# A change to a kernel

A Trainium2 kernel in raw Bass. Each change is traced through the code before it is run; then its result is given, and at the end why.

## The inputs

From the reference program:

~~~python
D_MODEL = 1024
BATCH = 1
SEQ = 512
DEPTH = 2
GRID_W = 64
CTX_LEN = 256
HEAD_DIM = 64
QBLK = 128
ROPE_THETA = 10000.0
EPS = 1e-6
NEG_INF = -1e30
A_HEADS = 8
A_KV_HEADS = 2
B_HEADS = 8
B_KV_HEADS = 2
B_WINDOW = 128
AB_SIZES = (A_HEADS * HEAD_DIM, A_KV_HEADS * HEAD_DIM, A_KV_HEADS * HEAD_DIM,
            B_HEADS * HEAD_DIM, B_KV_HEADS * HEAD_DIM, B_KV_HEADS * HEAD_DIM)
AB_HEADS = (A_HEADS, A_KV_HEADS, A_KV_HEADS, B_HEADS, B_KV_HEADS, B_KV_HEADS)
AB_SPLITS = (512, 640, 768, 1280, 1408)
AB_IN = 1536
AB_OUT = (A_HEADS + B_HEADS) * HEAD_DIM
C_HEADS = 8
C_V_DIM = 2 * HEAD_DIM
C_QK_WIDTH = C_HEADS * 2 * HEAD_DIM
C_IN = 2 * C_QK_WIDTH + C_HEADS * C_V_DIM
C_OUT = C_HEADS * C_V_DIM
N_EXPERTS = 64
TOP_K = 8
N_GROUPS = 8
TOPK_GROUPS = 4
EXPERT_HIDDEN = 256
SHARED_HIDDEN = 256
ROUTED_SCALE = 2.5
EBLK = 128
N_EVEN = (DEPTH + 1) // 2
N_ODD = DEPTH // 2
kernel_name = "hybrid_dit_gqa_window_diffattn_moe"
_drawn_inputs = setup_inputs
def setup_inputs(seed: int = 0) -> dict:
    key = jax.random.key(seed)
    ks = jax.random.split(key, 26)
    f32 = jnp.float32
    def nrm(k, shape, fan_in, gain=1.0):
        return jax.random.normal(k, shape, f32) * (gain * fan_in ** -0.5)
    def gain(k, shape):
        return 1.0 + 0.05 * jax.random.normal(k, shape, f32)
    return {
        "x": jax.random.normal(ks[0], (BATCH, SEQ, D_MODEL), f32),
        "c": jax.random.normal(ks[1], (BATCH, D_MODEL), f32),
        "ctx": jax.random.normal(ks[2], (BATCH, CTX_LEN, D_MODEL), f32),
        "c_ctx": jax.random.normal(ks[3], (D_MODEL,), f32),
        "ada_w": nrm(ks[4], (DEPTH, D_MODEL, 6 * D_MODEL), D_MODEL, 0.5),
        "ada_b": 0.02 * jax.random.normal(ks[5], (DEPTH, 6 * D_MODEL), f32),
        "norm_g": gain(ks[6], (DEPTH, 4, D_MODEL)),
        "ab_w_in": nrm(ks[7], (N_EVEN, D_MODEL, AB_IN), D_MODEL),
        "ab_w_out": nrm(ks[8], (N_EVEN, AB_OUT, D_MODEL), AB_OUT),
        "a_q_norm": gain(ks[9], (N_EVEN, HEAD_DIM)),
        "a_k_norm": gain(ks[10], (N_EVEN, HEAD_DIM)),
        "b_sink": 0.5 * jax.random.normal(ks[11], (N_EVEN, B_HEADS), f32),
        "c_w_in": nrm(ks[12], (N_ODD, D_MODEL, C_IN), D_MODEL),
        "c_w_out": nrm(ks[13], (N_ODD, C_OUT, D_MODEL), C_OUT),
        "c_lambda": 0.1 * jax.random.normal(ks[14], (N_ODD, 4, HEAD_DIM), f32),
        "c_subln_g": gain(ks[15], (N_ODD, C_V_DIM)),
        "router_w": nrm(ks[16], (DEPTH, D_MODEL, N_EXPERTS), D_MODEL),
        "router_bias": 0.01 * jax.random.normal(ks[17], (DEPTH, N_EXPERTS), f32),
        "exp_w1": nrm(ks[18], (DEPTH, N_EXPERTS, D_MODEL, EXPERT_HIDDEN), D_MODEL),
        "exp_w3": nrm(ks[19], (DEPTH, N_EXPERTS, D_MODEL, EXPERT_HIDDEN), D_MODEL),
        "exp_w2": nrm(ks[20], (DEPTH, N_EXPERTS, EXPERT_HIDDEN, D_MODEL), EXPERT_HIDDEN),
        "sh_w1": nrm(ks[21], (DEPTH, D_MODEL, SHARED_HIDDEN), D_MODEL),
        "sh_w3": nrm(ks[22], (DEPTH, D_MODEL, SHARED_HIDDEN), D_MODEL),
        "sh_w2": nrm(ks[23], (DEPTH, SHARED_HIDDEN, D_MODEL), SHARED_HIDDEN),
    }
def setup_inputs(seed=0):
    import zlib
    import numpy as np
    out = dict(_drawn_inputs(seed))
    spreads = {}
    factors = {'a_q_norm': 2.878, 'a_k_norm': 3.099, 'b_sink': 8.0}
    for name, (base, spread) in spreads.items():
        noise = np.random.default_rng([zlib.crc32(name.encode()), seed]).standard_normal(out[name].shape)
        drawn = base * np.exp(spread * noise) if base else spread * noise
        out[name] = __import__('jax').numpy.asarray(drawn.astype(out[name].dtype))
    for name, factor in factors.items():
        out[name] = (out[name] * factor).astype(out[name].dtype)
    return out
~~~

## The kernel

This version passes the check below. Parts that the changes do not touch are left out, as marked.

~~~python
import itertools
import math
from contextlib import ExitStack
import numpy as np
import concourse.bass as bass
from concourse import mybir
F32 = mybir.dt.float32
F32R = mybir.dt.float32r
BF16 = mybir.dt.bfloat16
I32 = mybir.dt.int32
U32 = mybir.dt.uint32
ALU = mybir.AluOpType
ACT = mybir.ActivationFunctionType
AX = mybir.AxisListType
P = 128
D = 1024
KD = D // P
SEQ, CTX = 512, 256
NTOK = SEQ + CTX
NT, CT = NTOK // P, CTX // P
DEPTH = 2
HD = 64
# ... lines 23 to 29 left out
E, TOPK, NG, TOPG = 64, 8, 8, 4
EG = E // NG
F = 256
KF = F // P
ROUTED_SCALE = 2.5
ROWS = TOPK + 1
RING = 3
LN_EXP = "natural_log_exp_and_others"
LAM_INIT = 0.8 - 0.6 * math.exp(-0.3)
# ... lines 39 to 45 stand in the diff
def host_constants():
    p = np.arange(P)
    row = np.arange(SEQ)
    inv = (np.float32(THETA) ** (-np.arange(HD // 4, dtype=np.float32) / np.float32(HD // 4))).astype(np.float32)
# ... lines 50 to 58 left out
    before = (p[:, None] < p[None, :]).astype(np.float32)
# ... lines 60 to 63 left out
    slots = np.broadcast_to(np.arange(P * (KMAX + 1), dtype=np.float32)[None], (P, P * (KMAX + 1)))
# ... lines 65 to 70 left out
def column(ap, k):
# ... lines 72 to 77 left out
    def sem(name):
        used.append(nc.alloc_semaphore(name=f"{phase}_{name}"))
        return used[-1]
# ... lines 81 to 98 left out
def project(nc, s, a, l, qt, kt, v):
# ... lines 100 to 111 left out
    def pieces_beside(n):
        every = len(rest) * KD
# ... lines 114 to 117 left out
    with ExitStack() as ctx:
        sb = lambda n, sh, dt=F32: ctx.enter_context(nc.sbuf_tensor(f"{n}_{l}", sh, dt))
        sem = phase_semaphores(nc, ctx, f"project{l}")
        ps = lambda n, w: ctx.enter_context(nc.psum_tensor(f"{n}_{l}", [P, w], F32))
# ... lines 122 to 149 left out
        hrow_ready, t_mm = sem("hrow_ready"), sem("t_mm")
# ... lines 151 to 156 left out
        HT = s.ho[:].rearrange("p (k n) -> p k n", k=KD)
        normed = [i for i, (c, t) in enumerate(items) if chunks[c]["norm"]]
        @block.sync
        def _(sp):
# ... lines 161 to 168 left out
            for c, ch in enumerate(chunks):
# ... lines 170 to 177 left out
                at = 0
# ... lines 179 to 216 left out
        def _(dve):
# ... lines 218 to 280 left out
            def head_part(n, t, src, dst, heads, gain):
                flat = src
                if gain is not None:
# ... lines 284 to 293 left out
                    flat = nv
# ... lines 295 to 422 left out
        def _(pe):
# ... lines 424 to 431 left out
            def modulation(q):
# ... lines 433 to 436 left out
                for j in range(4):
                    mm = nc.tensor.matmul(psT[n % 2][32 * j:32 * (j + 1), 0:512], s.silu[:, k, :], lead[:, q % 3, j * 512:(j + 1) * 512],
# ... lines 439 to 451 left out
            def first_piece(k):
                pe.wait_ge(first_in[k % SPOTS], 16 * (k // SPOTS + 1))
                place = spot[k % SPOTS].rearrange("p (v n h j) -> p v h n j", v=2, h=2, j=KH)
                for j in range(4):
                    mm = nc.tensor.matmul(psQ[1][32 * j:32 * (j + 1), :], s.silu[:, k, :], place[:, j // 2, j % 2, :, :],
# ... lines 457 to 472 left out
            for n, (c, t) in enumerate(items):
# ... lines 474 to 478 left out
                for k in range(KD):
                    mm = nc.tensor.matmul(psP[n % 2][:], HT[:, k, t * P:(t + 1) * P], s.ring[:, c % RING, k * 512:(k + 1) * 512],
# ... lines 481 to 493 left out
def renew(nc, s, a, l, qt, kt, v):
# ... lines 495 to 508 left out
    with ExitStack() as ctx:
        sb = lambda n, sh, dt=F32: ctx.enter_context(nc.sbuf_tensor(f"{n}_{l}", sh, dt))
        sem = phase_semaphores(nc, ctx, f"renew{l}")
        ps = lambda n, w: ctx.enter_context(nc.psum_tensor(f"{n}_{l}", [P, w], F32))
# ... lines 513 to 530 left out
        hrow_ready, t_mm, ht_ready = sem("hrow_ready"), sem("t_mm"), sem("ht_ready")
# ... lines 532 to 534 left out
        HT = s.ho[:].rearrange("p (k n) -> p k n", k=KD)
# ... lines 536 to 758 left out
def attend_ab(nc, s, a, qt, kt, v):
# ... lines 760 to 770 left out
    J = AH // GROUPS_KV
# ... lines 772 to 786 left out
    with ExitStack() as ctx:
        sb = lambda n, sh, dt=F32: ctx.enter_context(nc.sbuf_tensor(n, sh, dt))
        sem = phase_semaphores(nc, ctx, "attend_ab")
        ps = lambda n, w: ctx.enter_context(nc.psum_tensor(n, [P, w], F32))
# ... lines 791 to 823 left out
        def _(pe):
            def scores(p):
# ... lines 826 to 828 left out
                for i, (at, k0, w) in enumerate(runs):
                    for g in range(GROUPS_KV):
                        if p >= 1 and i == 0:
                            pe.wait_ge(top_ready, 2 * (p - 1) + g + 1)
                        mm = nc.tensor.matmul(psS[g][:, at * P:(at + w) * P], qt[g * HD:(g + 1) * HD, kind * J + j, t * P:(t + 1) * P],
# ... lines 834 to 853 left out
            def values(n, part):
# ... lines 855 to 860 left out
                for i in parts(n)[part]:
                    for g in range(GROUPS_KV):
                        mm = nc.tensor.matmul(psO[g * HD:(g + 1) * HD, :], v[:, keys[i][0], kind * P + g * HD:kind * P + (g + 1) * HD],
# ... lines 864 to 881 left out
        def _(dve):
# ... lines 883 to 894 left out
            def highest(p, g):
                n, j = pairs[p]
                t, kind, keys = groups[n]
                w, at = len(keys) * P, edge(n) * P
# ... lines 899 to 992 left out
def attend_c(nc, s, a, qt, kt, v):
    units = [(t, h) for t in range(SEQ // P) for h in range(CH)]
    n_units = len(units)
    NK = NT * P
    with ExitStack() as ctx:
        sb = lambda n, sh, dt=F32: ctx.enter_context(nc.sbuf_tensor(n, sh, dt))
        sem = phase_semaphores(nc, ctx, "attend_c")
        ps = lambda n, w: ctx.enter_context(nc.psum_tensor(n, [P, w], F32))
# ... lines 1001 to 1005 left out
        flat = sb("c_flat", [P, NK])
# ... lines 1007 to 1033 left out
        def _(pe):
            def scores(u):
                t, h = units[u]
                for lo, hi in ((0, 512), (512, NK)):
                    for m in range(2):
                        if u >= 1 and lo == 0:
                            pe.wait_ge(top_ready, 2 * (u - 1) + m + 1)
                        mm = nc.tensor.matmul(psS[m][:, lo:hi], qt[m * HD:(m + 1) * HD, h, t * P:(t + 1) * P],
# ... lines 1042 to 1044 left out
            def turn(u):
# ... lines 1046 to 1048 left out
                for i in range(NT):
                    at = bank_place(i, NT)
                    tr = nc.tensor.transpose(psT[:, at:at + P], dif[:, i * P:(i + 1) * P], s.ident[:])
                tr.then_inc(t_mm, 1)
            def values(u):
# ... lines 1054 to 1057 left out
                for i in range(NT):
                    mm = nc.tensor.matmul(psO[u % 2][:, 0:P], probT[u % 2][:, i * P:(i + 1) * P], v[:, i, h * P:(h + 1) * P],
# ... lines 1060 to 1167 left out
def settle(nc, s, a, l, tiles, r):
    n_t = len(tiles)
    T = n_t * P
    HB = 3
# ... lines 1172 to 1182 left out
    with ExitStack() as ctx:
        sb = lambda n, sh, dt=F32: ctx.enter_context(nc.sbuf_tensor(f"{n}_{l}", sh, dt))
        sem = phase_semaphores(nc, ctx, f"settle{l}")
        ps = lambda n, w: ctx.enter_context(nc.psum_tensor(f"{n}_{l}", [P, w], F32))
# ... lines 1187 to 1192 left out
        HT = sb("r_HT", [P, KD, T])
# ... lines 1194 to 1196 left out
        before, upto, ones = sb("r_before", [P, P], BF16), sb("r_upto", [P, E], BF16), sb("r_ones", [P, P], BF16)
# ... lines 1198 to 1200 left out
        ex, dn, sc, sel = (sb(f"r_{n}", [P, n_t, E]) for n in ("ex", "dn", "sc", "sel"))
# ... lines 1202 to 1223 left out
        psT, psZ, psG = ps("r_psT", 1024), ps("r_psZ", 512), ps("r_psG", 512)
# ... lines 1225 to 1228 left out
        y_mm, yrstd_ready, x_ready, xrstd_ready, hrow_ready = (sem(n) for n in ("y_mm", "yrstd_ready", "x_ready", "xrstd_ready", "hrow_ready"))
# ... lines 1230 to 1232 left out
        zero_ready, ones_ready, below_step = sem("zero_ready"), sem("ones_ready"), sem("below_step")
        h_mm, e_ready, g_ready, gt_mm, gt_ready, w_mm, w_ready = (
            sem(n) for n in ("h_mm", "e_ready", "g_ready", "gt_mm", "gt_ready", "w_mm", "w_ready"))
        h_out = [sem(f"h_out{i}") for i in range(HB)]
# ... lines 1237 to 1242 stand in the diff
        OT0 = s.ho[:].rearrange("p (c n) -> p c n", c=KD)
        W0 = s.ring[:].rearrange("p r n -> p (r n)")[:, 0:KD * D].rearrange("p (c n) -> p c n", c=KD)
        bc = s.ring[:, 2, :].rearrange("p (c v d) -> p c v d", c=2, v=2)
        w13 = s.ring[:, 0, :].rearrange("p (k n) -> p k n", k=KD)
        w2 = s.ring[:, 1, 0:KF * D].rearrange("p (k n) -> p k n", k=KF)
        o0 = 0 if l == 0 else CT
        @block.sync
        def _(sp):
# ... lines 1251 to 1257 left out
            for i in range(n_t):
                if i == n_t - 1:
                    sp.wait_ge(y_mm, n_t)
# ... lines 1261 to 1288 left out
        def _(pool):
# ... lines 1290 to 1292 left out
            for lo, hi in ((0, wide), (wide, D)):
                pool.dma_start(s.hrows[l][T:T + P, lo:hi], r.slots[:, 0:hi - lo]).then_inc(zero_out, 16)
            for i in range(2):
                nc.gpsimd.memset(below[i][:], 0.0).then_inc(below_step, 1)
            pool.wait_ge(zero_out, 32)
            pool.dma_start(r.slots[:], a["k_slots"]).then_inc(slots_in, 16)
            pool.wait_ge(below_step, 2)
            pool.wait_ge(blank_ready, 1)
            pool.dma_start(s.lists[l].rearrange("(p b) w -> p (b w)", p=P), r.lists[:].rearrange("p b w -> p (b w)")).then_inc(blank_out, 16)
            pool.wait_ge(mask_ready, 1)
            lo = E // 2
            nc.gpsimd.tensor_copy(below[0][:, :, lo + 1:], mask[:, :, 0:E - 1]).then_inc(below_step, 1)
            for i in range(6):
                pool.wait_ge(below_step, 3 + i)
                now = below[i % 2]
                nc.gpsimd.tensor_tensor(below[1 - i % 2][:, :, lo:], now[:, :, lo:], now[:, :, lo - (1 << i):lo + E - (1 << i)],
                                        ALU.add).then_inc(below_step, 1)
            pool.wait_ge(below_step, 9)
# ... lines 1311 to 1316 stand in the diff
                    enter(nc, s, pool, l, r, i, k)
            pool.wait_ge(entry_ready, TOPK)
        @block.tensor
        def _(pe):
# ... lines 1321 to 1327 left out
            def mix(i):
# ... lines 1329 to 1332 left out
                for c in range(2):
                    for k in range(KD):
# ... lines 1335 to 1338 left out
                        mm = nc.tensor.matmul(psY[i % 2][:, c * 512:(c + 1) * 512], head, w, start=(k == 0), stop=(k == KD - 1))
# ... lines 1340 to 1348 left out
            def logits(i):
# ... lines 1350 to 1352 left out
                for k in range(KD):
                    mm = nc.tensor.matmul(psZ[:, i * E:(i + 1) * E], HT[:, k, i * P:(i + 1) * P], rw[:, k, :], start=(k == 0), stop=(k == KD - 1))
# ... lines 1355 to 1370 left out
            def up_products(i):
# ... lines 1372 to 1376 left out
                for k in range(KD):
                    mm = nc.tensor.matmul(psH[i % 2], HT[:, k, i * P:(i + 1) * P], w13[:, k, :], start=(k == 0), stop=(k == KD - 1))
                mm.then_inc(h_mm, 1)
            def down_products(i):
# ... lines 1381 to 1389 left out
                for c in range(2):
                    for k in range(KF):
                        mm = nc.tensor.matmul(psW[:, c * 512:(c + 1) * 512], gT[i % 2][:, k * P:(k + 1) * P], w2[:, k, c * 512:(c + 1) * 512],
                                              start=(k == 0), stop=(k == KF - 1))
                mm.then_inc(w_mm, 1)
            def positions():
# ... lines 1396 to 1403 left out
                for i in range(n_t):
                    mm = nc.tensor.matmul(psT[:, 512:512 + E], ones[:], maskb[:, i, :], start=(i == 0), stop=(i == n_t - 1))
                mm.then_inc(count_mm, 1)
# ... lines 1407 to 1409 left out
                nc.tensor.matmul(psT[:, 640:640 + E], neT[0:E, :], upto[0:E, :], start=True, stop=True).then_inc(end_mm, 1)
            def turn_table():
                pe.wait_ge(rows_ready, 1)
# ... lines 1413 to 1418 stand in the diff
                    up_products(i + 1)
# ... lines 1420 to 1429 stand in the diff
            def link(ins):
                acts[0] += 1
                ins.then_inc(act_step, 1)
                act.wait_ge(act_step, acts[0])
            def copy_heads(i):
                act.wait_ge(t_mm, turn_no["o", i] + 1)
                if i >= 2:
                    act.wait_ge(y_mm, i - 1)
# ... lines 1438 to 1445 left out
            for i, t in enumerate(tiles):
                act.wait_ge(y_mm, i + 1)
# ... lines 1448 to 1481 left out
        def _(dve):
# ... lines 1483 to 1535 left out
            flat = sel[:].rearrange("p t (g e) -> p (t g) e", e=EG)
# ... lines 1537 to 1615 left out
            link(nc.vector.tensor_scalar(r.table[0:1, last + 1:last + 2], used[0:1, E - 1:E], 1.0, None, ALU.add))
            link(nc.vector.tensor_scalar(r.table[0:1, last + 2:last + 4], r.table[0:1, last:last + 2], 1, None, ALU.logical_shift_right))
            link(nc.vector.tensor_scalar(r.table[0:1, last + 4:last + 5], r.table[0:1, last + 2:last + 3], 2.0, -2.0, ALU.mult, ALU.add))
            link(nc.vector.tensor_scalar(r.table[0:1, last + 5:last + 6], r.table[0:1, last + 2:last + 3], 2.0, -4.0, ALU.mult, ALU.add))
            link(nc.vector.tensor_scalar(r.table[0:1, last + 6:last + 7], r.table[0:1, last + 2:last + 3], 1.0, -3.0, ALU.mult, ALU.add))
# ... lines 1621 to 1628 stand in the diff
            link(nc.vector.tensor_tensor(left[:], left[:], res1[:], ALU.add))
            for i in range(n_t):
                link(nc.vector.max(top8[:, i, :], left[:, i, :]))
            flat8 = top8[:].rearrange("p t k -> p (t k)")
# ... lines 1633 to 1639 left out
            dve.wait_ge(below_step, 9)
            rank_of = below[0][:, :, E // 2:]
            for k in range(TOPK):
                link(nc.vector.scalar_tensor_tensor(msel[:], rank_of, float(k), wt[:], ALU.is_equal, ALU.mult))
                nc.vector.tensor_reduce(r.entry[:, :, k, 2], msel[:], AX.X, ALU.add).then_inc(entry_ready, 1)
# ... lines 1645 to 1648 left out
def early_rows(l):
    return (CT, [TOPK, 0, 1, 2]) if l + 1 < DEPTH else (0, [TOPK] + list(range(TOPK)))
def early_place(s, l):
    at = 4096 if l + 1 < DEPTH else 0
    n = len(early_rows(l)[1])
# ... lines 1654 to 1659 stand in the diff
    nc.gpsimd.indirect_dma_start(s.lists[l], bass.IndirectOffsetOnAxis(ap=r.goal[:, i, TOPK - 1 - k:TOPK - k], axis=0), r.entry[:, i, k, :], None,
                                 bounds_check=P * P - 1, oob_is_err=False).then_inc(s.listed[l], 16)
def wait_for(eng, sem, value):
    if not isinstance(value, int) or value > 0:
        eng.wait_ge(sem, value)
def experts(nc, s, a, l, n_t, r):
    T = n_t * P
    PIECE = 4
    KP = KD // 2
    last = 3 * P
    w1, w3 = gate_weights(a, l)
    w2 = a["exp_w2"][l].rearrange("e (p k) n -> e p (k n)", k=KF)
    with ExitStack() as ctx:
        sb = lambda n, sh, dt=F32: ctx.enter_context(nc.sbuf_tensor(f"{n}_{l}", sh, dt))
        sem = phase_semaphores(nc, ctx, f"experts{l}")
        ps = lambda n, w: ctx.enter_context(nc.psum_tensor(f"{n}_{l}", [P, w], F32))
# ... lines 1676 to 1682 stand in the diff
        idxs, rows, gws = words[:, :, 0], words[:, :, 1], r.lists[:, :, 2]
        lists_in = sem("lists_in")
        gidx = [sb(f"e_gidx{i}", [P, 1], U32) for i in range(2)]
        sidx = [sb(f"e_sidx{i}", [P, 1], U32) for i in range(2)]
        tok = sb("e_tok", [P, 1])
        ge, g = sb("e_ge", [P, F]), sb("e_g", [P, F])
        gth, gtl = (sb(f"e_gt{n}", [P, F], F32R) for n in "hl")
        w2h, w2l = (sb(f"e_w2{n}", [P, KF, D], F32R) for n in "hl")
        ysb = [flat[:, PARTS * KD * F + i * D:PARTS * KD * F + (i + 1) * D] for i in range(2)]
# ... lines 1692 to 1702 stand in the diff
        block = ctx.enter_context(nc.Block())
        y_flat = s.yrows[l].rearrange("t j n -> (t j) n")
# ... lines 1705 to 1716 stand in the diff
        pairs = lambda eng: eng.value_load(r.table[0:1, last + 2:last + 3], min_val=16, max_val=(P - 6) // 2)
        ending = lambda eng: eng.value_load(r.table[0:1, last + 4:last + 5], min_val=2, max_val=P - 8)
        nearly = lambda eng: eng.value_load(r.table[0:1, last + 5:last + 6], min_val=2, max_val=P - 10)
        at_block = lambda b: bass.DynSlice(b, 1)
        @block.sync
        def _(sp):
            def load13(o, which=(0, 1)):
                load = load_at(sp, o)
                e = expert_of(load)
                for u in which:
# ... lines 1727 to 1729 left out
                    wait_for(sp, w13_lo, PIECE * (o - 2) + 3 + u)
                    sp.sem_inc(sp_clear, 1)
                    sp.dma_start(raw13[:, bass.DynSlice(part_of(load, u), 1), :, :].rearrange("p o k n -> p o (k n)"),
                                 w[bass.DynSlice(e, 1)].rearrange("e p n -> p e n")).then_inc(w13_in[u], 16)
# ... lines 1734 to 1745 left out
            sp.wait_ge(w13_lo, PIECE * used)
            sp.sem_inc(sp_clear, 1)
            if l + 1 < DEPTH:
                lo, hi = sections(l + 1)[0]["cols"][0]
                sp.dma_start(s.ring[:, 0, :].rearrange("p (k n) -> p k n", k=KD), steps(a["c_w_in"][0])[:, :, lo:hi]).then_inc(s.early_w, 16)
            first, ranks = early_rows(l)
            for i, j in enumerate(ranks):
                if j < TOPK:
                    sp.wait_ge(stored[0], 16 * (early + (j + 1) // 2))
                    sp.sem_inc(sp_clear, 1)
                    sp.wait_ge(stored[1], 16 * (early + j // 2))
                    sp.sem_inc(sp_clear, 1)
                sp.dma_start(early_place(s, l)[:, i, :], s.yrows[l][first * P:(first + 1) * P, j, :]).then_inc(s.early_y[l], 16)
        @block.gpsimd
        def _(pool):
            def gather(b, par):
# ... lines 1762 to 1770 stand in the diff
            def scatter(b, par):
                pool.wait_ge(y_ready, b + 1)
                pool.sem_inc(pool_clear, 1)
                nc.gpsimd.tensor_copy(sidx[par][:], rows[:, at_block(b)]).then_inc(s_copied, 1)
                pool.wait_ge(s_copied, b + 1)
                pool.sem_inc(pool_clear, 1)
# ... lines 1777 to 1809 stand in the diff
            scatter(2 * PASSES + 2, 0)
            with pool.Fori(PASSES + 1, n - 2) as i:
                gather(2 * i + 5, 1)
                scatter(2 * i + 1, 1)
                gather(2 * i + 6, 0)
# ... lines 1815 to 1820 left out
            pool.wait_ge(stored[0], 16 * (n + 1))
            pool.wait_ge(stored[1], 16 * n)
            pool.wait_ge(gathered[0], 16 * (n + 1))
            pool.wait_ge(gathered[1], 16 * n)
        @block.tensor
# ... lines 1826 to 1833 stand in the diff
                mm.then_inc(idx_mm, 1)
            def turn(b, m, par, k):
                if k == 0:
                    pe.wait_ge(gathered[par], 16 * m + 16)
                    wait_for(pe, x_lo, 2 * b)
                tr = nc.tensor.transpose(psT[:, k * P:(k + 1) * P], column(xg[par][:], k), s.ident[:])
                if k % (KD // 2) == KD // 2 - 1:
                    tr.then_inc(xt_mm, 1)
            def hidden(b, par, code, beside):
                o, half = order_in(code), half_in(code)
                wait_for(pe, g_ready, b - 1)
                for k in range(KD):
                    if k % KP == 0:
                        pe.wait_ge(x_hi, 2 * b + 1 + k // KP)
                        pe.wait_ge(w13_lo, PIECE * o + 2 * (k // KP) + 2)
# ... lines 1849 to 1852 left out
                for k in range(KD):
                    if k % (KD // 2) == 0:
                        pe.wait_ge(x_lo, 2 * b + 1 + k // (KD // 2))
                    mm = nc.tensor.matmul(psH[par][:], xl[par][:, k * P:(k + 1) * P], w13h[:, bass.DynSlice(half, 1), :, k, :],
# ... lines 1857 to 1864 left out
            def down(b, between, out=psY, ahead=0):
# ... lines 1866 to 1875 left out
                pe.wait_ge(gt_lo, b + 1)
                for k in range(KF):
                    for c in range(2):
                        mm = nc.tensor.matmul(out[:, c * 512:(c + 1) * 512], gtl[:, k * P:(k + 1) * P],
                                              w2h[:, k, c * 512:(c + 1) * 512], start=False, stop=(k == KF - 1))
                mm.then_inc(y_mm, 1)
            def step(b, m, par, code, later=None, first=False):
# ... lines 1883 to 1887 left out
                if first:
                    index(b + 4, par, later)
                else:
# ... lines 1891 to 1900 stand in the diff
                code = codes(pe, 2 * i + 2, 6)
                step(2 * i + 2, i + 1, 0, code[0], code[4])
                step(2 * i + 3, i + 2, 1, code[1], code[5])
            with pe.Fori(PASSES, n - 1) as i:
# ... lines 1905 to 1914 left out
        def _(act):
            def load2(o, e, half):
                act.dma_start(raw2[:, half, :, :], w2[e].rearrange("e p n -> p e n").rearrange("p e (k n) -> p e k n", k=KF)).then_inc(w2_in, 16)
# ... lines 1918 to 1949 left out
            def rows_in(b, par):
                wait_for(act, h_mm, b - 1)
                for j in range(2):
                    act.wait_ge(xt_mm, 2 * b + 1 + j)
                    nc.scalar.copy(xh[par][:, j * 512:(j + 1) * 512], psT[:, j * 512:(j + 1) * 512]).then_inc(x_hi, 1)
            def rows_out(b, m, par, src=psY):
                act.wait_ge(y_mm, b + 1)
                wait_for(act, stored[par], 16 * m)
                nc.scalar.activation(ysb[par][:], src[:], ACT.Copy, scale=gws[:, at_block(b)]).then_inc(y_ready, 1)
# ... lines 1959 to 1965 left out
                split2(b, code)
                gate(b)
            n = pairs(act)
# ... lines 1969 to 1976 stand in the diff
            act.sem_inc(act_clear, 1)
            load2(1, first[1], slice(1, 2))
            step(1, 0, 1, code[1], code[3])
# ... lines 1980 to 1991 left out
            loads = act.value_load(r.table[0:1, last + 1:last + 2], min_val=9, max_val=E + 1)
            act.wait_ge(w2_in, 16 * loads)
            act.sem_inc(act_clear, 1)
# ... lines 1995 to 2012 stand in the diff
                with dve.If((code & 7) == 0):
                    o, half, parts = order_in(code), half_in(code), parts_in(code)
                    for j in range(PIECE):
                        u, k = j % 2, slice(j // 2 * KP, (j // 2 + 1) * KP)
                        dve.wait_ge(w13_hi, PIECE * o + j + 1)
                        raw = raw13[:, bass.DynSlice(parts[u], 1), k, :].rearrange("p o k n -> p o (k n)")
                        high, low = (x[:, bass.DynSlice(half, 1), u, k, :].rearrange("p o k n -> p o (k n)") for x in (w13h, w13l))
                        nc.vector.tensor_tensor(low, raw, high.bitcast(F32), ALU.subtract).then_inc(w13_lo, 1)
            def product(b, par):
                dve.wait_ge(e_ready, b + 1)
                wait_for(dve, gt_mm, b)
                nc.vector.tensor_tensor(g[:], ge[:], psH[par][:, F:2 * F], ALU.mult).then_inc(g_ready, 1)
            def rows_in(b, par):
                for j in range(2):
                    dve.wait_ge(x_hi, 2 * b + 1 + j)
                    c = slice(j * 512, (j + 1) * 512)
                    nc.vector.tensor_tensor(xl[par][:, c], psT[:, c], xh[par][:, c].bitcast(F32), ALU.subtract).then_inc(x_lo, 1)
            def rest2(b, code):
                for k in range(KF):
                    dve.wait_ge(w2_hi, KF * b + k + 1)
                    raw = raw2[:, bass.DynSlice(half_in(code), 1), k, :].rearrange("p o n -> p (o n)")
                    nc.vector.tensor_tensor(w2l[:, k, :], raw, w2h[:, k, :].bitcast(F32), ALU.subtract).then_inc(w2_lo, 1)
            def gate(b):
                dve.wait_ge(gt_hi, b + 1)
                nc.vector.tensor_tensor(gtl[:], psG[:, 0:F], gth[:].bitcast(F32), ALU.subtract).then_inc(gt_lo, 1)
            def step(b, par, code, later, latest=None):
                rows_in(b + 1, 1 - par)
                product(b, par)
                if latest is not None:
                    choose(b + 5, 1 - par, latest)
                rest13(b + 2, later)
                if latest is not None:
                    indices(b + 4)
                rest2(b, code)
# ... lines 2047 to 2058 stand in the diff
            with dve.Fori(0, PASSES) as i:
                code = codes(dve, 2 * i + 2, 7)
                step(2 * i + 2, 0, code[0], code[2], code[5])
                step(2 * i + 3, 1, code[1], code[3], code[6])
            with dve.Fori(PASSES, n - 1) as i:
# ... lines 2064 to 2072 left out
    last = l == DEPTH - 1
# ... lines 2074 to 2077 left out
        sb = lambda n, sh, dt=F32: ctx.enter_context(nc.sbuf_tensor(f"{n}_{l}", sh, dt))
        sem = phase_semaphores(nc, ctx, f"combine{l}")
# ... lines 2080 to 2184 left out
def hybrid_backbone(nc, a, stop=None):
    with ExitStack() as top:
        s = Core()
        s.X = top.enter_context(nc.sbuf_tensor("X", [P, NT, D], F32))
        s.ring = top.enter_context(nc.sbuf_tensor("ring", [P, RING, 4096], F32))
        s.mod = nc.dram_tensor("mod_rows", [DEPTH, 2, 6, D], F32, kind="Internal").ap()
        s.hrows = [nc.dram_tensor(f"h_rows{l}", [(NTOK if l == 0 else SEQ) + P, D], F32, kind="Internal").ap() for l in range(DEPTH)]
        s.yrows = [nc.dram_tensor(f"y_rows{l}", [NTOK if l == 0 else SEQ, ROWS, D], F32, kind="Internal").ap() for l in range(DEPTH)]
        s.ident = top.enter_context(nc.sbuf_tensor("ident", [P, P], F32))
        s.silu = top.enter_context(nc.sbuf_tensor("silu", [P, KD, 32], F32))
        s.eps = top.enter_context(nc.sbuf_tensor("eps", [P, 1], F32))
        s.xrstd = top.enter_context(nc.sbuf_tensor("xrstd", [P, NT], F32))
# ... lines 2197 to 2202 stand in the diff
            tiles = list(range(NT)) if l == 0 else list(range(CT, NT))
            n_t = len(tiles)
            with ExitStack() as layer:
                sb = lambda n, sh, dt=F32: layer.enter_context(nc.sbuf_tensor(f"{n}_{l}", sh, dt))
                r = Core()
                r.tab = sb("tab", [P, n_t, E, 6], BF16)
                r.posm = sb("posm", [P, E, n_t])
                r.spare = sb("spare", [P, 1])
                r.slots = sb("slots", [P, P * (KMAX + 1)])
                r.table = sb("table", [1, 3 * P + 8], I32)
                r.lists = sb("lists", [P, P, 4])
                r.entry = sb("entry", [P, n_t, TOPK, 4])
# ... lines 2215 to 2243 left out
~~~

## The check

Each version is built for the chip and then run in the instruction-level simulator with its race detector on. The run must end, and the outputs must be finite and agree with the reference within bounds. A version can fail by a data race, a semaphore race, a deadlock, NaN or inf, wrong values, a read of memory that it has not written, or a refusal by the build. The simulator fills memory that was never written with NaN and refuses most reads of bytes that still belong to an earlier tile.

## Change 1, to the kernel above

~~~diff
--- before.py
+++ after.py
@@ -39,7 +39,8 @@
 KMAX = NTOK // P
 PARTS = 4
 FIRST = 3
-PASSES = 8
+PASSES = 6
+READY = 2
 AHEAD = 2 * PASSES + 6
 EARLY_RANKS = (2, 0)
 NEG = -1e30
@@ -1237,6 +1238,8 @@
         w_out = [sem(f"w_out{i}") for i in range(2)]
         zero_out, slots_in, table_ready = sem("zero_out"), sem("slots_in"), sem("table_ready")
         blank_ready, blank_out, entry_ready = sem("blank_ready"), sem("blank_out"), sem("entry_ready")
+        sel_ready, idx_mm, tok_ready, idx_ready, clean = (sem(n) for n in ("sel_ready", "idx_mm", "tok_ready", "idx_ready", "clean"))
+        marked, tok = [sb(f"r_marked{i}", [P, n_t, P], BF16) for i in range(READY)], sb("r_tok", [P, 1])
         goal, goali, high, first = sb("r_goal", [P, n_t * TOPK]), sb("r_goali", [P, n_t * TOPK], I32), sb("r_high", [P, 2, n_t * TOPK], I32), sb("r_first", [P, E])
         block = ctx.enter_context(nc.Block())
         O = s.ho[:].rearrange("p (t n) -> p t n", t=NT)
@@ -1311,6 +1314,18 @@
             nc.gpsimd.tensor_copy(r.tab[:, :, :, 5], below[0][:, :, lo:]).then_inc(below_step, 1)
             pool.wait_ge(slots_in, 16)
             pool.wait_ge(blank_out, 16)
+            pool.wait_ge(hrow_ready, n_t)
+            for b in range(READY):
+                nc.gpsimd.memset(row_places(s)[:, b, :], 0.0).then_inc(clean, 1)
+            pool.wait_ge(clean, READY)
+            pool.wait_ge(zero_out, 32)
+            for i in range(HB):
+                pool.wait_ge(h_out[i], 16 * len(range(i, n_t, HB)))
+            index = r.lists[:].bitcast(U32)
+            for b in range(READY):
+                pool.wait_ge(idx_ready, b + 1)
+                nc.gpsimd.indirect_dma_start(row_places(s)[:, b, :], None, s.hrows[l], bass.IndirectOffsetOnAxis(ap=index[:, b, 0:1], axis=0),
+                                             bounds_check=T, oob_is_err=False).then_inc(s.gathered[l][b], 16)
             for k in range(EARLY_RANKS[l]):
                 pool.wait_ge(entry_ready, k + 1)
                 for i in range(n_t):
@@ -1413,6 +1428,14 @@
                 for j in range(3):
                     tr = nc.tensor.transpose(psT[0:1, j * P:(j + 1) * P], rows[:, j:j + 1], s.ident[:])
                 tr.then_inc(rows_mm, 1)
+            def mark_index(b, code):
+                pe.wait_ge(sel_ready, b + 1)
+                if b:
+                    pe.wait_ge(idx_ready, b)
+                for t in range(n_t):
+                    mm = nc.tensor.matmul(psZ[:, 0:6], marked[b][:, t, :], r.tab[:, t, bass.DynSlice(code_expert(code), 1), :],
+                                          start=(t == 0), stop=(t == n_t - 1))
+                mm.then_inc(idx_mm, 1)
             up_products(0)
             for i in range(n_t):
                 if i + 1 < n_t:
@@ -1420,10 +1443,16 @@
                 if i == 2:
                     block_ends()
                 down_products(i)
+                if i == 3:
+                    code = list_codes(nc, r, pe, 0, READY)
+                    for b in range(READY):
+                        mark_index(b, code[b])
                 if i == 0:
                     positions()
                 if i == 2:
                     turn_table()
+                    pe.wait_ge(table_ready, 1)
+                    pe.wait_ge(below_step, 10)
         @block.scalar
         def _(act):
             acts = [0]
@@ -1621,8 +1650,22 @@
             link(nc.vector.tensor_copy(r.table[0:1, last + 7:last + 8], used[0:1, E - 1:E]))
             dve.wait_ge(rows_mm, 1)
             nc.vector.tensor_copy(r.table[0:1, 0:last], psT[0:1, 0:last]).then_inc(table_ready, 1)
+            dve.wait_ge(table_ready, 1)
+            code = list_codes(nc, r, dve, 0, READY)
+            for b in range(READY):
+                mark_rows(nc, r, marked[b][:], code[b], n_t).then_inc(sel_ready, 1)
             for i in range(4, min(5, n_t)):
                 shared_gate(i)
+            column = r.lists[:].bitcast(U32)
+            dve.wait_ge(blank_out, 16)
+            for b in range(READY):
+                dve.wait_ge(idx_mm, b + 1)
+                nc.vector.tensor_reduce(tok[:], psZ[:, 3:5], AX.X, ALU.add).then_inc(tok_ready, 1)
+                nc.vector.tensor_reduce(r.lists[:, b:b + 1, 2], psZ[:, 0:3], AX.X, ALU.add)
+                dve.wait_ge(tok_ready, 2 * b + 1)
+                nc.vector.tensor_scalar(column[:, b:b + 1, 0], tok[:], float(T + P), r.spare[:, 0:1], ALU.add, ALU.min).then_inc(tok_ready, 1)
+                dve.wait_ge(tok_ready, 2 * b + 2)
+                nc.vector.scalar_tensor_tensor(column[:, b:b + 1, 1], column[:, b:b + 1, 0], float(ROWS), psZ[:, 5:6], ALU.mult, ALU.add).then_inc(idx_ready, 1)
             link(nc.vector.tensor_tensor(first[:], end, nb[:], ALU.subtract))
             link(nc.vector.tensor_scalar(first[:], first[:], 2048.0, None, ALU.mult))
             link(nc.vector.tensor_tensor(left[:], mask[:], first[:].unsqueeze(1).to_broadcast([P, n_t, E]), ALU.mult))
@@ -1654,6 +1697,20 @@
     return s.ring[:].rearrange("p r n -> p (r n)")[:, at:at + n * D].rearrange("p (j n) -> p j n", j=n)
 def raw_places(s):
     return s.ring[:].rearrange("p r n -> p (r n)")[:, 0:PARTS * KD * F].rearrange("p (o k n) -> p o k n", o=PARTS, n=F)
+def row_places(s):
+    at = PARTS * KD * F + KF * D
+    return s.ring[:].rearrange("p r n -> p (r n)")[:, at:at + 2 * D].rearrange("p (i n) -> p i n", i=2)
+def list_codes(nc, r, eng, b, n):
+    return nc.values_load_multi_w_load_instructions(r.table[0:1, bass.DynSlice(b + P, n)], engines=[eng.engine], min_val=0,
+                                                    max_val=512 * E * E - 1, skip_runtime_bounds_check_because="settle clamps every entry")[1]
+def code_expert(code):
+    return (code >> 15).with_bounds(min_val=0, max_val=E - 1)
+def code_piece(code):
+    return ((code & 7) * P).with_bounds(min_val=0, max_val=KMAX * P)
+def mark_rows(nc, r, out, code, n_t):
+    return nc.vector.tensor_tensor(out, r.slots[:, bass.DynSlice(code_piece(code), P)].unsqueeze(1).to_broadcast([P, n_t, P]),
+                                   r.posm[:, bass.DynSlice(code_expert(code), 1), :].rearrange("p e t -> p t e").to_broadcast([P, n_t, P]),
+                                   ALU.is_equal)
 def gate_weights(a, l):
     return [a[name][l].rearrange("e (p k) n -> e p (k n)", p=P) for name in ("exp_w1", "exp_w3")]
 def enter(nc, s, pool, l, r, i, k):
@@ -1676,7 +1733,7 @@
         flat = s.ring[:].rearrange("p r n -> p (r n)")
         raw13, raw2 = raw_places(s), sb("e_raw2", [P, 2, KF, D])
         w13h, w13l = (sb(f"e_w13{n}", [P, 2, 2, KD, F], F32R) for n in "hl")
-        xg = [flat[:, PARTS * KD * F + (KF + i) * D:PARTS * KD * F + (KF + i + 1) * D] for i in range(2)]
+        xg = [row_places(s)[:, i, :] for i in range(2)]
         xh, xl = ([sb(f"e_x{n}{i}", [P, D], F32R) for i in range(2)] for n in "hl")
         sel = [sb(f"e_sel{i}", [P, n_t, P], BF16) for i in range(2)]
         words = r.lists[:].bitcast(U32)
@@ -1692,11 +1749,11 @@
         psT, psY = ps("e_psT", 1024), ps("e_psY", 1024)
         psH = [ps(f"e_psH{i}", 512) for i in range(2)]
         psG, psI = ps("e_psG", 512), ps("e_psI", 512)
-        gathered, stored = ([sem(f"{n}{i}") for i in range(2)] for n in ("gathered", "stored"))
-        (w2_in, w13_hi, w13_lo, sel_ready, idx_mm, tok_ready, idx_ready, g_copied, s_copied, xg_clean, xt_mm, x_hi,
+        gathered, stored = s.gathered[l], [sem(f"stored{i}") for i in range(2)]
+        (w2_in, w13_hi, w13_lo, sel_ready, idx_mm, tok_ready, idx_ready, g_copied, s_copied, xt_mm, x_hi,
          x_lo, h_mm, e_ready, g_ready, gt_mm, gt_hi, gt_lo, y_mm, y_ready, pool_clear, sp_clear, act_clear, w2_hi, w2_lo) = (sem(n) for n in (
              "w2_in", "w13_hi", "w13_lo", "sel_ready", "idx_mm", "tok_ready", "idx_ready", "g_copied", "s_copied",
-             "xg_clean", "xt_mm", "x_hi", "x_lo", "h_mm", "e_ready", "g_ready", "gt_mm", "gt_hi", "gt_lo", "y_mm", "y_ready",
+             "xt_mm", "x_hi", "x_lo", "h_mm", "e_ready", "g_ready", "gt_mm", "gt_hi", "gt_lo", "y_mm", "y_ready",
              "pool_clear", "sp_clear", "act_clear", "w2_hi", "w2_lo"))
         w13_in = s.w13_in[l]
         slots = r.slots
@@ -1705,12 +1762,11 @@
         def entry(eng, row, b, top):
             return eng.value_load(r.table[0:1, bass.DynSlice(b + row * P, 1)], min_val=0, max_val=top)
         def codes(eng, b, n):
-            return nc.values_load_multi_w_load_instructions(r.table[0:1, bass.DynSlice(b + P, n)], engines=[eng.engine], min_val=0,
-                                                            max_val=512 * E * E - 1, skip_runtime_bounds_check_because="settle clamps every entry")[1]
+            return list_codes(nc, r, eng, b, n)
         order_in = lambda code: (code >> 9) & (E - 1)
         half_in = lambda code: (code >> 9) & 1
         parts_in = lambda code: [((code >> at) & 7).with_bounds(min_val=0, max_val=PARTS - 1) for at in (6, 3)]
-        expert_in = lambda code: (code >> 15).with_bounds(min_val=0, max_val=E - 1)
+        expert_in = code_expert
         load_at = lambda eng, o: entry(eng, 2, o, 64 * E - 1)
         expert_of = lambda load: (load >> 6).with_bounds(min_val=0, max_val=E - 1)
         part_of = lambda load, u: ((load >> (3 - 3 * u)) & 7).with_bounds(min_val=0, max_val=PARTS - 1)
@@ -1762,9 +1818,9 @@
                 wait_for(pool, xt_mm, 2 * (b - 1))
                 pool.sem_inc(pool_clear, 1)
                 if isinstance(b, int) and b < AHEAD:
-                    pool.wait_ge(idx_ready, b + 1)
+                    pool.wait_ge(idx_ready, b + 1 - READY)
                 nc.gpsimd.tensor_copy(gidx[par][:], idxs[:, at_block(b)]).then_inc(g_copied, 1)
-                pool.wait_ge(g_copied, b + 1)
+                pool.wait_ge(g_copied, b + 1 - READY)
                 pool.sem_inc(pool_clear, 1)
                 nc.gpsimd.indirect_dma_start(xg[par][:], None, s.hrows[l], bass.IndirectOffsetOnAxis(ap=gidx[par][:, 0:1], axis=0),
                                              bounds_check=T, oob_is_err=False).then_inc(gathered[par], 16)
@@ -1777,33 +1833,29 @@
                 nc.gpsimd.indirect_dma_start(y_flat, bass.IndirectOffsetOnAxis(ap=sidx[par][:, 0:1], axis=0), ysb[par][:], None,
                                              bounds_check=ROWS * T - 1, oob_is_err=False).then_inc(stored[par], 16)
             n = pairs(pool)
-            for par in range(2):
-                nc.gpsimd.memset(xg[par][:], 0.0).then_inc(xg_clean, 1)
-            pool.wait_ge(xg_clean, 2)
             some = iter([(i, k) for k in range(EARLY_RANKS[l], TOPK) for i in range(n_t)])
             def listing(count):
                 for i, k in itertools.islice(some, count):
                     enter(nc, s, pool, l, r, i, k)
-            gather(0, 0)
-            gather(1, 1)
             gather(2, 0)
             gather(3, 1)
-            listing(TOPK * n_t - n_t * EARLY_RANKS[l] - 4 * PASSES)
             gather(4, 0)
             scatter(0, 0)
             for i in range(PASSES):
                 gather(2 * i + 5, 1)
-                listing(2)
+                listing(3)
                 scatter(2 * i + 1, 1)
                 gather(2 * i + 6, 0)
-                listing(2)
-                scatter(2 * i + 2, 0)
-            gather(2 * PASSES + 5, 1)
-            scatter(2 * PASSES + 1, 1)
+                listing(3)
+                if i + 1 < PASSES:
+                    scatter(2 * i + 2, 0)
             pool.wait_ge(s.listed[l], 16 * TOPK * n_t)
             pool.sem_inc(pool_clear, 1)
             pool.dma_start(r.lists[:, AHEAD:, :].rearrange("p b w -> p (b w)"),
                            s.lists[l].rearrange("(p b) w -> p (b w)", p=P)[:, 4 * AHEAD:]).then_inc(lists_in, 16)
+            scatter(2 * PASSES, 0)
+            gather(2 * PASSES + 5, 1)
+            scatter(2 * PASSES + 1, 1)
             pool.wait_ge(lists_in, 16)
             pool.sem_inc(pool_clear, 1)
             gather(2 * PASSES + 6, 0)
@@ -1826,8 +1878,8 @@
         def _(pe):
             def index(b, par, code):
                 e = expert_in(code)
-                pe.wait_ge(sel_ready, b + 1)
-                wait_for(pe, idx_ready, b)
+                pe.wait_ge(sel_ready, b + 1 - READY)
+                wait_for(pe, idx_ready, b - READY)
                 for t in range(n_t):
                     mm = nc.tensor.matmul(psI[:, 0:6], sel[par][:, t, :], r.tab[:, t, bass.DynSlice(e, 1), :],
                                           start=(t == 0), stop=(t == n_t - 1))
@@ -1891,10 +1943,10 @@
                     down(b - 1, (lambda: index(b + 4, par, later)) if later is not None else (lambda: None))
             n = pairs(pe)
             code = codes(pe, 0, 6)
-            for b in range(4):
-                index(b, b % 2, code[b])
             for k in range(KD):
                 turn(0, 0, 0, k)
+            for b in range(READY, 4):
+                index(b, b % 2, code[b])
             step(0, 0, 0, code[0], code[4], True)
             step(1, 1, 1, code[1], code[5])
             with pe.Fori(0, PASSES) as i:
@@ -1969,8 +2021,8 @@
             code = codes(act, 0, 4)
             first = [bass.DynSlice(expert_of(load_at(act, o)), 1) for o in range(2)]
             load2(0, first[0], slice(0, 1))
+            rows_in(0, 0)
             split13(0, code[0])
-            rows_in(0, 0)
             split13(1, code[1])
             step(0, 0, 0, code[0], code[2])
             act.wait_ge(w2_in, 16)
@@ -1995,18 +2047,15 @@
         @block.vector
         def _(dve):
             def choose(b, par, code):
-                e, at = expert_in(code), ((code & 7) * P).with_bounds(min_val=0, max_val=KMAX * P)
-                wait_for(dve, idx_mm, b - 1)
-                nc.vector.tensor_tensor(sel[par][:], slots[:, bass.DynSlice(at, P)].unsqueeze(1).to_broadcast([P, n_t, P]),
-                                        r.posm[:, bass.DynSlice(e, 1), :].rearrange("p e t -> p t e").to_broadcast([P, n_t, P]),
-                                        ALU.is_equal).then_inc(sel_ready, 1)
+                wait_for(dve, idx_mm, b - 1 - READY)
+                mark_rows(nc, r, sel[par][:], code, n_t).then_inc(sel_ready, 1)
             def indices(b):
-                dve.wait_ge(idx_mm, b + 1)
+                dve.wait_ge(idx_mm, b + 1 - READY)
                 nc.vector.tensor_reduce(tok[:], psI[:, 3:5], AX.X, ALU.add).then_inc(tok_ready, 1)
                 nc.vector.tensor_reduce(gws[:, at_block(b)], psI[:, 0:3], AX.X, ALU.add)
-                dve.wait_ge(tok_ready, 2 * b + 1)
+                dve.wait_ge(tok_ready, 2 * b + 1 - 2 * READY)
                 nc.vector.tensor_scalar(idxs[:, at_block(b)], tok[:], float(T + P), r.spare[:, 0:1], ALU.add, ALU.min).then_inc(tok_ready, 1)
-                dve.wait_ge(tok_ready, 2 * b + 2)
+                dve.wait_ge(tok_ready, 2 * b + 2 - 2 * READY)
                 nc.vector.scalar_tensor_tensor(rows[:, at_block(b)], idxs[:, at_block(b)], float(ROWS), psI[:, 5:6], ALU.mult,
                                                ALU.add).then_inc(idx_ready, 1)
             def rest13(b, code):
@@ -2047,12 +2096,13 @@
                 gate(b)
             n = pairs(dve)
             code = codes(dve, 0, 7)
-            for b in range(5):
-                choose(b, b % 2, code[b])
-                if b:
-                    indices(b - 1)
+            choose(2, 0, code[2])
+            choose(3, 1, code[3])
+            rows_in(0, 0)
             rest13(0, code[0])
-            rows_in(0, 0)
+            indices(2)
+            choose(4, 0, code[4])
+            indices(3)
             rest13(1, code[1])
             step(0, 0, code[0], code[2], code[5])
             step(1, 1, code[1], code[3], code[6])
@@ -2197,6 +2247,7 @@
         s.early_w, s.early_y = top.enter_context(nc.semaphore("early_w")), [top.enter_context(nc.semaphore(f"early_y{l}")) for l in range(DEPTH)]
         s.lists = [nc.dram_tensor(f"lists{l}", [P * P, 4], F32, kind="Internal").ap() for l in range(DEPTH)]
         s.listed = [top.enter_context(nc.semaphore(f"listed{l}")) for l in range(DEPTH)]
+        s.gathered = [[top.enter_context(nc.semaphore(f"gathered{l}{u}")) for u in range(2)] for l in range(DEPTH)]
         s.w13_in = [[top.enter_context(nc.semaphore(f"w13_in{l}{u}")) for u in range(2)] for l in range(DEPTH)]
         s.wo_in = [top.enter_context(nc.semaphore(f"wo_in{i}")) for i in range(2)]
         for l in range(DEPTH):
~~~

### Trace

1. Hunks in order.
   - `PASSES` 8 to 6 and `READY = 2`, so `AHEAD` is 18.
   - `settle` gains five semaphores, `marked` (two [P, n_t, 128] BF16) and `tok`.
   - Pool in `settle`: waits `hrow_ready`, clears `row_places`, waits `h_out`, issues two gathers on `s.gathered[l][b]`.
   - PE in `settle`: `mark_index` into `psZ[:, 0:6]` at i == 3, and two waits at i == 2.
   - DVE in `settle`: two `mark_rows`, later two index computations into `r.lists`.
   - New helpers.
   - `experts`: `xg` from `row_places`, `gathered` from `s`, `xg_clean` gone, counts shifted by `READY`, start-up orders and the Pool listing schedule changed.
   - Top level: four `gathered` semaphores.

2. Region. `row_places` starts at 4·8·256 + 2·1024 = 10240 and holds 2·1024 floats, ending at 12288, the ring's end. The old `xg[0]` started at 8192 + 2048 = 10240, so it is the same place. `ysb` holds 8192 to 10239. In `settle`, W0 covers 0 to 8191, `w13` is ring row 0 and `w2` is 4096 to 6143. Only `bc` (ring row 2, 8192 to 12287) overlaps. Its use is for the h rows, and `pool.wait_ge(hrow_ready, n_t)` stands before the memset. The increment lines of `hrow_ready` are left out.

3. DRAM source of the early gather. Rows T to T+127 are zeroed by two DMAs, closed by `zero_out` 32. Tile rows: for n_t = 6 and HB = 3 the `h_out` waits are 32, 32, 32; for n_t = 4 they are 32, 16, 16. The DMA page requires a full completion count, and these are multiples of 16. The memset before the gather is closed by `clean` at 2.

4. PE in `settle`. `below_step` counts 2 memsets + 1 copy + 6 adds + the `r.tab` column 5 copy = 10, so the wait for 10 is reachable and covers column 5. `table_ready` covers PE's value load. Both n_t = 6 and n_t = 4 reach i == 3. `mark_index(0)` needs `sel_ready` 1, and b = 1 needs `idx_ready` 1, so `psZ` is not overwritten before its reads. Operands are BF16 from SBUF, output is 6 fp32 columns of one bank, and start is set only at t == 0.

5. Could PE and DVE block each other at i == 3? For n_t = 6, PE issues `up_products(4)`, `down_products(3)`, then marks. DVE has issued both marks, then does `shared_gate(4)`, whose product is already queued, then waits `idx_mm` 1. `mark_index(1)` waits `idx_ready` 1, which DVE gives before it asks for `idx_mm` 2. No cycle shows in the printed lines.

6. DVE writes to `r.lists`. The blank DMA reads all of `r.lists`; `dve.wait_ge(blank_out, 16)` closes that pair. The `tok` chain for b = 0 waits 1 and 2, for b = 1 waits 3 and 4, matching two increments each. Pool gathers with `index[:, b, 0:1]` after `idx_ready` b+1.

7. What does `mark_rows` read? It reads `r.slots[:, ...]` and `r.posm`, with codes from `r.table`. The table is closed by `dve.wait_ge(table_ready, 1)`. `r.posm` is written in left-out lines.
   `r.slots` has two contents in `settle`. It is first the source of the zero DMAs, then Pool runs `pool.dma_start(r.slots[:], a["k_slots"]).then_inc(slots_in, 16)`. The Trainium skill's DMA page says that only the arrived full increment means the data has landed. The DVE read therefore needs a path from `slots_in` 16.

8. Look for that path. DVE waits `rows_mm` and `table_ready` before the marks. `rows_mm` comes from PE's `turn_table` after `rows_ready`. Pool's own `pool.wait_ge(slots_in, 16)` comes after the last `below_step` increment, so `below_step` at 10 does not carry that wait. Pool's later increments, `clean` and the gathers, are not waited on by DVE before the marks. DVE's `blank_out` wait stands after the marks. In the version before the change the printed reader of `slots` is `choose` in `experts`, behind the phase end, where Pool's wait was enough. The added reader in `settle` has no wait of its own. Whether left-out DVE lines wait `slots_in` earlier cannot be seen. On the printed lines, the DMA write and DVE's `is_equal` read are unordered.

9. `experts` counts. Indices 2 to 17 give `idx_ready` 16. `gather(2)` waits 1, `gather(17)` waits 16, and `gather(18)` comes after `lists_in`. DVE steps 0 to 13 call `indices(4)` to `indices(17)`. `choose(4)` waits `idx_mm` 1, the reader of `sel[0]`; `choose(5)` waits 2; `choose(18)` waits 15. `g_copied` is 1 at `gather(2)`.

10. Start-up order. PE runs `turn(0)` first, on `gathered[0]` 16 from `settle`. ACT `rows_in(0, 0)` follows `xt_mm`, and DVE `rows_in(0, 0)` follows `x_hi`. DVE then runs `rest13(0)`, needing ACT's split, then `indices(2)`, `choose(4)`, `indices(3)`. `index(3)` waits `idx_ready` 1 and `index(4)` waits 2, both given before `rest13(1)`. Pool's `gather(2)` waits `xt_mm` 2 and `gather(3)` waits 4, from `turn(1)`, which needs no gather but the early ones. No cycle.

11. Listing. Layer 0 leaves 48 − 12 = 36 entries, and six passes of 3 + 3 take 36. Layer 1 has 32 and takes all before running out. The wait for 16·8·n_t is met. Middle trip i = 3: gather 11, scatter 7, gather 12, scatter 8. Last trip i = 5: gather 15, scatter 11, gather 16; scatter 12 follows the list DMA. Then gather 17, scatter 13, gather 18, scatter 14. None is missed, and the DMA writes columns 18 up only.

12. Tail and space. `gathered` totals are the old ones, since each parity moved one gather. `marked` adds 3072 bytes a partition in `settle`; the total cannot be formed. The local name `column` in DVE's function matters only if a left-out line there calls `column(...)`; none is printed.

13. Weighing. Deadlock counts, listing totals and the ring region close. What stays open is step 7: the moved reader of `r.slots` is ordered only with the table, not with the `k_slots` DMA. The DMA is normally finished long before, so values would likely be right, but the detector judges ordering. The forecast is a data race on `r.slots` between Pool's DMA and the first `mark_rows` in `settle`, with the reservation that a wait could sit in left-out DVE lines.

Verdict before the run: it fails with a data race (chance of passing: 38 in 100).

### Result

The version passed the check.

## Why change 1 passed

A near version failed with a data race:

~~~text
RaceCondition: Single-core race (core 0)
WRITE(lists_0) without proper synchronization with prior op READ(lists_0) that updates settle0_blank_out to 16, but this WRITE only waited on settle0_blank_out >= 0 since its last clear or decrement (208 increments before that are not counted). The prior op is SDMA packets on SWDGE queue 0 (qPoolDynamic) engines 0,1,2,3,4,5,6,7,8,9,10,11,12,13,14,15 (#13 on engine 0).
[cut]
~~~

From that version to this one:

~~~diff
--- before.py
+++ after.py
@@ -40,5 +40,5 @@
 PARTS = 4
 FIRST = 3
-PASSES = 8
+PASSES = 6
 READY = 2
 AHEAD = 2 * PASSES + 6
@@ -1658,4 +1658,5 @@
                 shared_gate(i)
             column = r.lists[:].bitcast(U32)
+            dve.wait_ge(blank_out, 16)
             for b in range(READY):
                 dve.wait_ge(idx_mm, b + 1)
@@ -1839,20 +1840,21 @@
             gather(2, 0)
             gather(3, 1)
-            listing(TOPK * n_t - n_t * EARLY_RANKS[l] - 4 * PASSES)
             gather(4, 0)
             scatter(0, 0)
             for i in range(PASSES):
                 gather(2 * i + 5, 1)
-                listing(2)
+                listing(3)
                 scatter(2 * i + 1, 1)
                 gather(2 * i + 6, 0)
-                listing(2)
-                scatter(2 * i + 2, 0)
-            gather(2 * PASSES + 5, 1)
-            scatter(2 * PASSES + 1, 1)
+                listing(3)
+                if i + 1 < PASSES:
+                    scatter(2 * i + 2, 0)
             pool.wait_ge(s.listed[l], 16 * TOPK * n_t)
             pool.sem_inc(pool_clear, 1)
             pool.dma_start(r.lists[:, AHEAD:, :].rearrange("p b w -> p (b w)"),
                            s.lists[l].rearrange("(p b) w -> p (b w)", p=P)[:, 4 * AHEAD:]).then_inc(lists_in, 16)
+            scatter(2 * PASSES, 0)
+            gather(2 * PASSES + 5, 1)
+            scatter(2 * PASSES + 1, 1)
             pool.wait_ge(lists_in, 16)
             pool.sem_inc(pool_clear, 1)
~~~

The tightest place is the first early DVE write into `r.lists`. Pool issues the blank DMA, which reads all of `r.lists` and signals `blank_out`. `settle` now also writes columns 0 and 1 of that tile: `tensor_reduce(r.lists[:, b:b+1, 2], ...)` and two index writes.

No printed chain but the new wait orders those writes. PE waits `below_step` 10 before its marks, and DVE waits `idx_mm`, but Pool's tenth increment follows only the issue of the blank DMA. Pool's own `pool.wait_ge(blank_out, 16)` sends nothing that DVE waits for before that write. What closes it is `dve.wait_ge(blank_out, 16)`. The rule comes from the DMA page: only the full 16 means that all of the DMA is done.

The near version lacks that line. Its message names a WRITE of `lists_0` against a prior READ signalled by `settle0_blank_out`, with only `>= 0` waited. The writer is likely the first DVE `tensor_reduce` into column 0; the message does not name it. The reader is the blank DMA.

The other differing lines keep their counts: layer 0 has 48 − 12 = 36 late entries and 6 passes of 3 + 3 list 36. The reload of `r.lists` starts at column `AHEAD` = 18, while `indices` in `experts` fills columns 2 to 17. Chip behaviour: not run.

The trace in hindsight. Step 8 went wrong, and step 13 rested the forecast on it: "the DMA write and DVE's `is_equal` read are unordered". It assumed that no printed `slots_in` wait on DVE meant no order. The printed lines neither prove nor refute that order; the pass shows that the detector found one for `mark_rows` reading `r.slots`. They do show that `slots_in` is an existing `settle` semaphore, and DVE lines before the marks are left out, so the finding deserved no more than an open question.

Step 13's "The DMA is normally finished long before" cites no line of the code and no page.

Step 6 named the real hazard and its closing line correctly, but did not test the tempting substitute, `below_step` 10, which follows issue and not completion. Step 4 did not ask whether the earlier contents of `psZ` had been read before `mark_index` overwrote them. The recounts in steps 3, 9 and 11 hold: `h_out` 32, 32, 32 or 32, 16, 16; `idx_ready` 16; 36 listings.

To carry over. When a compute write to a tile is moved ahead into a phase where a DMA still reads that tile, check that the writing engine itself has a path from the DMA's full completion count; another engine's increment that follows only the DMA's issue, and not its completion, does not give one.
